# A change to a kernel

A Trainium2 kernel in raw Bass. Each change is traced through the code before it is run; then its result is given, and at the end why.

## The inputs

From the reference program:

~~~python
D_MODEL = 1024
BATCH = 1
SEQ = 256
DEPTH = 2
CTX_LEN = 256
GRID_W = 64
N_MIXERS = 4
Q_BLOCK = 128
ROPE_THETA = 10000.0
NORM_EPS = 1e-6
N_MOD = 9
D_FF = 2816
NEG_INF = -1e30
DA_QK_DIM = 64
DA_HEADS = D_MODEL // (2 * DA_QK_DIM)
DA_V_DIM = 2 * DA_QK_DIM
DA_QKV = 2 * DA_HEADS * 2 * DA_QK_DIM + DA_HEADS * DA_V_DIM
GA_HEAD_DIM = 128
GA_HEADS = D_MODEL // GA_HEAD_DIM
GA_KV_HEADS = 2
MLA_HEADS = 16
MLA_Q_RANK = 256
MLA_KV_RANK = 128
MLA_NOPE_DIM = 64
MLA_ROPE_DIM = 32
MLA_V_DIM = 64
SWA_HEAD_DIM = 64
SWA_HEADS = D_MODEL // SWA_HEAD_DIM
SWA_KV_HEADS = 2
WINDOW = 128
BAND = Q_BLOCK + 2 * WINDOW
DEPTH_2 = 1
HEAD_DIM = 64
DSA_GROUPS = ((128, 1), (512, 4), (2048, 16))
DSA_HEADS_PER_GROUP = 4
DSA_HEADS = DSA_HEADS_PER_GROUP * len(DSA_GROUPS)
MOBA_HEADS = 8
MOBA_BLOCK = 256
MOBA_TOPK = 3
MOBA_Q_CHUNK = 64
D_FF_2 = ((8 * D_MODEL // 3 + 127) // 128) * 128
DSA_WIDTH = DSA_HEADS * HEAD_DIM
MOBA_WIDTH = MOBA_HEADS * HEAD_DIM
EPS = 1e-6
NEG = -1e30
def setup_inputs(seed=0):
    out = dict(first_inputs(seed))
    for name, value in second_inputs(seed + 1).items():
        if name != "x":
            out[name + "_2"] = value
    return out
def setup_inputs(seed=0):
    import zlib
    import numpy as np
    out = dict(_drawn_inputs(seed))
    spreads = {}
    factors = {'da_subln': 4.321,
     'ga_q_norm': 8.0,
     'ga_k_norm': 8.0,
     'norm_ffn1_2': 8.0,
     'norm_mix_2': 8.0,
     'norm_ffn2_2': 23.447,
     'norm_final_2': 8.123}
    for name, (base, spread) in spreads.items():
        noise = np.random.default_rng([zlib.crc32(name.encode()), seed]).standard_normal(out[name].shape)
        drawn = base * np.exp(spread * noise) if base else spread * noise
        out[name] = __import__('jax').numpy.asarray(drawn.astype(out[name].dtype))
    for name, factor in factors.items():
        out[name] = (out[name] * factor).astype(out[name].dtype)
    return out
~~~

## The kernel

This version passes the check below. Parts that the changes do not touch are left out, as marked.

~~~python
import numpy as np
import concourse.bass as bass
import concourse.mybir as mybir
D = 1024
CH = D // 128
CTX, SEQ = 256, 256
TOK = CTX + SEQ
FULL, LAT = slice(0, TOK), slice(CTX, TOK)
DFF = 2816
FCH = DFF // 128
EPS = 1e-6
MASKED = -1e30
GRID_W = 64
THETA = 10000.0
RING = 6
AHEAD = 4
TW = 1024
# ... lines 18 to 23 left out
MODS = 9 * CH
ADA_SLOTS = 4
# ... lines 26 to 41 left out
def sub_blocks():
    spec = [("ffn", FULL, FULL, 0, 0), ("da", FULL, FULL, 0, 1), ("ffn", FULL, FULL, 0, 2),
            ("ffn", FULL, FULL, 1, 0), ("ga", FULL, LAT, 1, 1), ("ffn", LAT, LAT, 1, 2),
            ("ffn", LAT, LAT, None, 0), ("b2", LAT, LAT, None, 1), ("ffn", LAT, LAT, None, 2)]
    ada, at = {}, ADA_FIRST
    for n, body in ((0, (FCH - ADA_FREE) // 2), (2, (FCH - ADA_FREE) // 2), (3, None)):
        out_tiles = sum(ADA_OUT) if body is not None else 0
        body = body if body is not None else (2 * MODS - at) // 4
        ada[n] = (at, body, out_tiles)
        at += 4 * body + out_tiles
    assert at == 2 * MODS
    body_tiles = {"ffn": 2 * FCH, "da": 3 * DA_HEADS, "ga": 2 * GA_KV + GA_HEADS, "b2": 30 + 3 * CH}
    out, t, f, norms, sums, gated, pieces = [], 0, 0, 0, 0, 0, 0
    for n, (kind, tok_in, tok_out, layer, part) in enumerate(spec):
# ... lines 56 to 62 stand in the diff
        sums += len(halves(tok_out))
        if layer is not None:
            gated += len(halves(tok_out))
            pieces += len(b["pieces"])
        b["out_tiles"] = 3 * CH if kind == "ffn" else CH
        t = b["t_out"] + b["out_tiles"]
        f += kind == "ffn"
        out.append(b)
    cols = [TW] * t
    for b in out:
        if b["kind"] == "ffn":
# ... lines 74 to 77 left out
def out_pieces(kind, tok):
    if tok == LAT:
        return [(j, LAT, {"ffn": 4 + j % 2, "b2": j % 2, "ga": (0, 1, 4, 5)[j % 4]}[kind]) for j in range(CH)]
    first, banks = (6, (4, 5, 0, 1)) if kind == "ffn" else (2, (4, 5, 0, 1))
# ... lines 82 to 88 left out
def mixer_plan(kind, t0):
# ... lines 90 to 128 left out
    def add(op, x):
# ... lines 130 to 146 left out
        u["blocks"] = [(g, kt) for g in range(len(u["set"]["v"])) for kt in range(u["tiles"])]
# ... lines 148 to 152 left out
    def add_part(part):
# ... lines 154 to 156 left out
        it, _, k1 = part
# ... lines 158 to 161 left out
        op, it, _ = pending.pop(n)
# ... lines 163 to 166 left out
        for n, (_, _, due) in enumerate(pending):
# ... lines 168 to 181 left out
    first = [it for st in sets for it in st["items"]][:3 if kind == "ga" else 4]
# ... lines 183 to 191 left out
    for part in lead:
# ... lines 193 to 199 left out
        last = sets[-1]["s"]
# ... lines 201 to 224 left out
        for part in mine[:third]:
# ... lines 226 to 232 left out
        for part in mine[third:2 * third]:
# ... lines 234 to 248 left out
        for part in mine[2 * third:]:
# ... lines 250 to 260 left out
def build(nc, A):
    F32, F32R = mybir.dt.float32, mybir.dt.float32r
    ACT, ALU, AX = mybir.ActivationFunctionType, mybir.AluOpType, mybir.AxisListType
    BLOCKS, COLS = sub_blocks()
# ... lines 265 to 269 left out
    U0 = H0 + CH * TOK * 4
    GU0 = U0 + 2 * CH * TOK * 4
    RING0 = GU0 + 2 * FCH * TOK * 4
    MISC0 = RING0 + 2 * RING * TW * 4
    def region(start):
        at = [start]
        def take(name, shape, dt=F32):
            t = nc.alloc_sbuf_tensor_at(name, [128, *shape], dt, offset=at[0])
            at[0] += (int(np.prod(shape)) * 4 + 31) // 32 * 32
            return t
        return take, at
# ... lines 281 to 293 stand in the diff
    first_b = take("first_b", [9, D])
    take, _ = region(U0)
    sq_first = take("sq_first", [CH, TOK])
    take, _ = region(U0 + CH * TOK * 4)
    lam_t = take("lam_t", [2, DA_QK])
    take, _ = region(GU0 + (FCH - ADA_FREE) * TOK * 4)
    ada_hi = take("ada_hi", [2, D])
    take, _ = region(GU0 + (2 * FCH - ADA_FREE) * TOK * 4)
    ada_lo = take("ada_lo", [2, D])
    take, _ = region(U0 + CH * TOK * 4)
    ada_out = take("ada_out", [ADA_SLOTS, D])
    take, _ = region(GU0)
    v1 = take("v1", [4, TOK])
    take, at = region(GU0)
# ... lines 308 to 319 left out
    take, at = region(MIX0)
# ... lines 321 to 325 left out
    take, _ = region(MIX0 - (2 * SEQ + 2 * 768 + 2 * 768 + 2048) * 4)
    sig_a, sig_b, mg = take("sig_a", [2, SEQ]), take("sig_b", [2, SEQ]), take("mg", [2, SEQ])
    take, _ = region(RING0)
    w_raw, w_hi = take("w_raw", [RING, TW]), take("w_hi", [RING, TW], F32R)
    take, _ = region(RING0)
    w_lo = take("w_lo", [RING, TW], F32R)
    take, at = region(MISC0)
# ... lines 333 to 335 left out
    a_col, g_col = take("a_col", [12, CH]), take("g_col", [12, CH])
    ones = take("ones", [128])
    rstd = take("rstd", [TOK])
    sqsum = rstd
    sq = take("sq", [2, TOK])
    s_up = sq
# ... lines 342 to 346 left out
    psum = nc.alloc_psum_tensor("psum", [128, 8, 512], F32)
    PVB, SUMS, RSTD = 2, 6, 7
# ... lines 349 to 354 left out
    sem = nc.alloc_semaphore
    raw_landed = [sem(f"raw_landed{i}") for i in range(RING)]
    ada_landed = [sem(f"ada_landed{i}") for i in range(ADA_SLOTS)]
    hi_ready, lo_ready, tile_used = sem("hi_ready"), sem("lo_ready"), sem("tile_used")
    cond_in, tables_in, consts_in, dist_in = sem("cond_in"), sem("tables_in"), sem("consts_in"), sem("dist_in")
    h_in = [sem("h_low_in"), sem("h_high_in")]
    set_up = sem("set_up")
    silu_c_ready, ada_dot, m_done, coefs = sem("silu_c_ready"), sem("ada_dot"), sem("m_done"), sem("coefs")
    silu_t_ready, scale_step = sem("silu_t_ready"), sem("scale_step")
    scale_in, shift_in = [sem(f"scale_in{c}") for c in range(CH)], [sem(f"shift_in{c}") for c in range(CH)]
    first_sq, first_sum, first_rstd = sem("first_sq"), sem("first_sum"), sem("first_rstd")
    shift_sum, shift_ready = sem("shift_sum"), sem("shift_ready")
    lam_sum, lam_exp, lam_ready, lam_step = sem("lam_sum"), sem("lam_exp"), sem("lam_ready"), sem("lam_step")
    h_ready, hsq_ready, hacc_ready, hss_ready = sem("h_ready"), sem("hsq_ready"), sem("hacc_ready"), sem("hss_ready")
# ... lines 369 to 374 stand in the diff
    sqsum_zero, ymul_ready = sem("sqsum_zero"), sem("ymul_ready")
    out_ready, out_done = sem("out_ready"), sem("out_done")
    MS = {}
    for kind in ("da", "ga", "b2"):
        MS[kind] = {name: sem(f"{kind}_{name}") for name in (
            "proj_evac", "turn_ready", "turn_free0", "turn_free1", "rs_ready", "normed", "qk_ready", "s_ready", "biased",
            "max_part", "max_ready", "exp_done", "recip", "comb_part", "pc_ready", "pv_ready", "osq_ready",
            "o_evac", "on_ready", "ohi_ready", "olo_ready")}
    sig_ready, gate_part, gate_sum, mhi_ready, merged_ready = (sem("sig_ready"), sem("gate_part"), sem("gate_sum"),
                                                               sem("mhi_ready"), sem("merged_ready"))
    PAIR0, ADA0 = 2, 2
    def conds(b):
        if b["layer"] is None:
            return [(b["tok"], None)]
        both = [(slice(0, CTX), 2 * b["layer"] + 1), (LAT, 2 * b["layer"])]
        return [x for x in both if b["tok"] in (FULL, x[0])]
# ... lines 391 to 398 left out
    def u_count(b, p, c):
        return 2 * c + p + 1 if b["n"] == 0 else CH * (b["up"] + p) + c + 1
    def other(tok):
        return slice(0, CTX) if tok == LAT else LAT
    def v_count(b, p, c):
        return 2 * c + p + 1 if b["n"] == 0 else CH * (b["vp"] + p) + c + 1
    def plain_gain(b, c):
        g = COL["norm2"] + b["part"] * CH + c
        return col[:, g:g + 1]
# ... lines 408 to 413 stand in the diff
        return [i for i, (_, tok, _) in enumerate(b["pieces"]) if tok == half]
    def bank_before(b, i):
        return max((k for k in range(i) if b["pieces"][k][2] == b["pieces"][i][2]), default=None)
    def piece_end(b, i):
        j, tok, _ = b["pieces"][i]
        if b["split"] and tok == LAT:
            splits = [x for x in BLOCKS if x["split"] and x["n"] < b["n"]]
            return lat_done, sum(len(tail_of(x, LAT)) for x in splits) + tail_of(b, LAT).index(i) + 1
        parts = len(out_parts(b["kind"]))
        return tile_used, b["t_out"] + parts * (j + 1)
    LATE = {"ffn": {"m": 0, "v3": 1}, "da": {"r1": 0, "r4": 1, "m": 2, "v0": 3, "v2": 4, "v4": 5}}
# ... lines 425 to 428 left out
    def pair_bank(m):
        return PAIR_BANKS[m % 3]
# ... lines 431 to 468 left out
    def _(sp):
# ... lines 470 to 473 left out
        def load_ada(phase, n, slot):
            if n >= ADA_FIRST + ADA_SLOTS:
                sp.wait_ge(m_done, n - ADA_SLOTS + 1)
            sp.dma_start(ada_tile(phase, slot), A["ada_w"][n]).then_inc(ada_landed[slot], 16)
        def load(src, t):
            if t >= RING:
                sp.wait_ge(tile_used, t - RING + 1)
            sp.dma_start(w_raw[:, t % RING, 0:COLS[t]], src).then_inc(raw_landed[t % RING], 16)
# ... lines 482 to 493 left out
        for b in BLOCKS:
            t0 = b["t_body"]
            if b["kind"] == "ffn":
                first, body_steps, out_tiles = b["ada"]
# ... lines 498 to 500 left out
                if body_steps and t0:
                    sp.wait_ge(tile_used, t0)
# ... lines 503 to 508 left out
                for j in range(CH):
# ... lines 510 to 512 left out
                    if out_tiles and j < len(ADA_OUT):
                        sp.wait_ge(tile_used, b["t_out"])
                        sp.wait_ge(m_done, first)
                        for x in range(sum(ADA_OUT[:j]), sum(ADA_OUT[:j + 1])):
                            load_ada("output", first + x, x % ADA_SLOTS)
            elif b["kind"] == "b2":
                load_whole(A["b2_qkv"], t0, 0, RING)
                sp.wait_ge(tile_used, t0)
# ... lines 521 to 536 left out
    def _(pool):
        def rest(t):
            slot, cols = t % RING, COLS[t]
# ... lines 540 to 550 left out
    def _(act):
        logs = [0]
        scalar = nc.scalar
        def head(t):
            slot, cols = t % RING, COLS[t]
            act.wait_ge(raw_landed[slot], 16 * (t // RING + 1))
            scalar.activation(w_hi[:, slot, 0:cols], w_raw[:, slot, 0:cols], ACT.Copy).then_inc(hi_ready, 1)
        def tile_done(t):
            act.wait_ge(tile_used, t + 1)
# ... lines 560 to 564 left out
        def refill(t):
            heads_to(t + AHEAD)
        def rstd_of(out, ss, scale, ready, freed=None, log=None):
# ... lines 568 to 576 left out
            scalar.activation(out, log, ACT.Exp, scale=-0.5).then_inc(ready, 1)
        act.wait_ge(cond_in, 16)
        scalar.preload_act_table_set(SILU_SET)
        scalar.activation(silu_t[:, :, :], silu_t[:, :, :], ACT.Silu).then_inc(silu_t_ready, 1)
        for c in range(CH):
            if c % 4 == 0:
                act.wait_ge(h_in[c // 4], 16)
            scalar.activation(sq_first[:, c, :], h[:, c, :], ACT.Square).then_inc(first_sq, 1)
        def square(nb, p, tok, c):
# ... lines 586 to 588 left out
            scalar.activation(sq_of(c, tok), h[:, c, tok], ACT.Square).then_inc(hsq_ready, 1)
# ... lines 590 to 597 left out
        def u_high(nb, p, tok, c):
            if nb["raw"]:
                act.wait_ge(h_ready, CH * (nb["np"] + p) + c + 1)
                scalar.activation(u_hi[:, c, tok], h[:, c, tok], ACT.Identity, scale=plain_gain(nb, c)).then_inc(uhi_ready, 1)
                return
            act.wait_ge(v1_ready, v_count(nb, p, c))
            if nb["layer"] is None:
                scalar.activation(u_hi[:, c, tok], v1[:, c % 4, tok], ACT.Copy).then_inc(uhi_ready, 1)
            else:
                (_, m), = conds({**nb, "tok": tok})
                scalar.activation(u_hi[:, c, tok], v1[:, c % 4, tok], ACT.Identity, bias=shift_of(nb, m, c))\
                      .then_inc(uhi_ready, 1)
        def first_norm(b):
            heads_to(0)
            act.wait_ge(consts_in, 32)
            scalar.activation(silu_c[:, :, :], silu_c[:, :, :], ACT.Silu).then_inc(silu_c_ready, 1)
# ... lines 614 to 616 left out
            rstd_of(rstd[:, :], psum[:, SUMS, :], 1.0 / D, first_rstd)
            act.wait_ge(lam_sum, 2)
            scalar.activation(small[:, 4:6], small[:, 2:4], ACT.Exp).then_inc(lam_exp, 1)
            heads_to(1)
            for c in range(CH):
                act.wait_ge(shift_sum, c + 1)
                bias = COL["ada_b"] + c
                scalar.activation(mcol[:, :, c:c + 1], psum[:, SUMS + c % 2, 0:2].rearrange("p (c o) -> p c o", o=1),
                                  ACT.Identity, bias=col[:, bias:bias + 1]).then_inc(shift_ready, 1)
                act.wait_ge(shift_ready, c + 1)
# ... lines 627 to 637 stand in the diff
            def at(point):
                i = late_piece(b, point)
                if i is not None:
                    piece_square(b, i)
                if b["split"] and point in HEADS_AT:
                    heads_to(t0 + HEADS_AT[point])
            for p, tok in enumerate(halves(b["tok_out"])):
                if b["layer"] is not None:
                    rstd_y(b, p, tok)
                    for c in range(CH):
                        if nb.get("raw"):
# ... lines 649 to 654 left out
                if nb.get("raw"):
                    heads_to(t0 + 5)
                rstd_h(nb, p, tok)
                if nb["n"] < len(BLOCKS):
                    for c in range(CH if not nb["raw"] else 0):
                        u_high(nb, p, tok, c)
                        if p == 0:
                            at(f"v{c}")
                    heads_to(t0 + 5)
        def ffn_body(b):
            tok, f, t0 = b["tok"], b["f"], b["t_body"]
            scalar.preload_act_table_set(SILU_SET)
# ... lines 667 to 678 stand in the diff
            scalar.preload_act_table_set(EXP_SET)
        def output(b):
            parts, pieces = out_parts(b["kind"]), b["pieces"]
            t_end = b["t_out"] + b["out_tiles"]
            if b["split"]:
                mine = [i for i, (_, tok, _) in enumerate(pieces) if tok != halves(FULL)[1]]
                for i in mine:
                    j, tok, _ = pieces[i]
                    if tok == LAT:
                        if i == mine[-2 if b["kind"] == "ffn" else -4]:
                            heads_to(t_end - 1)
                        piece_square(b, i)
                        continue
                    for p in range(len(parts)):
                        t = b["t_out"] + len(parts) * j + p
                        tile_done(t)
                        if p == len(parts) - 1:
                            piece_square(b, i)
                        heads_to(min(t + AHEAD, t_end - 1))
                return
            nb = BLOCKS[b["n"] + 1] if b["n"] + 1 < len(BLOCKS) else END
            for i, (j, tok, _) in enumerate(pieces):
                for p in range(len(parts)):
# ... lines 702 to 707 stand in the diff
                    if nb.get("raw"):
                        u_high(nb, 0, LAT, j)
                    square(nb, 0, LAT, j)
        def mixer(b):
            kind = b["kind"]
            S = MS[kind]
            order, _, n_first = plans[kind]
            scale = {"da": DA_QK ** -0.5, "ga": GA_DIM ** -0.5, "b2": 1.0}[kind]
            normed, last_oss = 0, None
            ss_turn = {}
            def evacuate(x):
# ... lines 719 to 721 left out
                if x["norm"]:
# ... lines 723 to 726 left out
                    scalar.activation(n_sq[:, x["idx"] % 2, x["tok"]], src, ACT.Square).then_inc(S["proj_evac"], 1)
                else:
                    s = HEAD64 ** -0.5 if kind == "b2" and x["what"] == "q" else 1.0
                    scalar.activation(dst, src, ACT.Copy, scale=s).then_inc(S["proj_evac"], 1)
                refill(x["t"])
            for op, x, turn in order:
# ... lines 733 to 738 left out
                elif op == "ss":
                    act.wait_ge(S["turn_ready"], turn + 1)
                    if normed:
                        act.wait_ge(S["normed"], normed)
# ... lines 743 to 758 left out
                elif op == "T":
                    u, a, e = x
                    act.wait_ge(S["turn_ready"], turn + 1)
                    scalar.activation(probT[:, u["U"] % 2, a * 128:e * 128], psum[:, TURN[turn % 2], 0:(e - a) * 128],
                                      ACT.Copy).then_inc(turn_freed(S, turn)[0], 1)
                elif op == "O":
                    act.wait_ge(S["pv_ready"], x["last_unit"] + 1)
                    s = x["s"]
                    if kind == "da":
# ... lines 768 to 770 left out
                        scalar.activation(o_sq[:, :], psum[:, PVB, :], ACT.Square).then_inc(S["osq_ready"], 1)
                    elif kind == "ga":
                        scalar.activation(o_hi[:, s, LAT], psum[:, pv_bank(kind, s), LAT], ACT.Copy).then_inc(S["ohi_ready"], 1)
# ... lines 774 to 778 left out
                elif op == "oss":
# ... lines 780 to 782 left out
                    scalar.activation(o_hi[:, x["s"], :], o_raw[:, :], ACT.Copy).then_inc(S["ohi_ready"], 1)
        def gates(b):
            scalar.preload_act_table_set(SIG_SET)
            t0 = b["t_body"] + 30
            for j in range(CH):
                for n, sig in ((0, sig_a), (1, sig_b)):
                    tile_done(t0 + 3 * j + n)
                    scalar.activation(sig[:, j % 2, :], psum[:, 4 * (j % 2) + n, 0:SEQ], ACT.Sigmoid).then_inc(sig_ready, 1)
# ... lines 791 to 805 left out
    def _(dve):
        vec = nc.vector
# ... lines 808 to 812 left out
        for c in range(1, CH):
# ... lines 814 to 817 left out
            vec.tensor_tensor(sq_first[:, c, :] if c == CH - 1 else total, sq_first[:, 0, :] if c == 1 else total,
                              sq_first[:, c, :], ALU.add).then_inc(first_sum, 1)
# ... lines 820 to 833 left out
        def ada(tile, n, junk):
# ... lines 835 to 842 left out
            vec.tensor_scalar(mcol[:, :, n:n + 1], ada_sum[:, n % 2, :].rearrange("p (c o) -> p c o", o=1),
                              col[:, bias:bias + 1], None, ALU.add).then_inc(m_done, 1)
        def ada_tile_in(n, slot):
            dve.wait_ge(ada_landed[slot], 16 * (1 + (n - ADA_FIRST) // ADA_SLOTS))
        n_coefs = [0]
        def ada_finish(n0, n1):
            dve.wait_ge(m_done, n1)
            for layer in range(2):
                for part in range(3):
                    scale, gate = (MODS * layer + (3 * part + w) * CH for w in (1, 2))
                    pre = COL["norm_g"] + (6 * layer + 2 * part) * CH
                    post = pre + CH
                    for c in range(2):
                        n = 3 * (2 * layer + c) + part
                        if n0 < scale + CH <= n1:
                            vec.scalar_tensor_tensor(out=a_col[:, n, :], in0=mcol[:, c, scale:scale + CH], scalar=1.0,
                                                     in1=col[:, pre:pre + CH], op0=ALU.add, op1=ALU.mult).then_inc(coefs, 1)
                            n_coefs[0] += 1
                        if n0 < gate + CH <= n1:
                            vec.scalar_tensor_tensor(out=g_col[:, n, :], in0=mcol[:, c, gate:gate + CH],
                                                     scalar=1.0 if part == 1 else 0.5, in1=col[:, post:post + CH],
                                                     op0=ALU.mult, op1=ALU.mult).then_inc(coefs, 1)
# ... lines 865 to 871 left out
        def hacc(nb, p, tok, c):
# ... lines 873 to 880 left out
            vec.tensor_tensor(out, sq_of(0, tok) if c == 1 else total, sq_of(c, tok), ALU.add).then_inc(hacc_ready, 1)
        def v_part(nb, p, tok, c, r=None):
            (_, m), = conds({**nb, "tok": tok})
            vec.scalar_tensor_tensor(out=v1[:, c % 4, tok], in0=h[:, c, tok], scalar=norm_gain(nb, m, c),
                                     in1=psum[:, RSTD, tok] if r is None else r[:, tok],
                                     op0=ALU.mult, op1=ALU.mult).then_inc(v1_ready, 1)
        def u_low(nb, p, tok, c):
            (_, m), = conds({**nb, "tok": tok})
            dve.wait_ge(uhi_ready, u_count(nb, p, c))
            if nb["raw"]:
                last = vec.scalar_tensor_tensor(out=u_lo[:, c, tok], in0=h[:, c, tok], scalar=plain_gain(nb, c),
                                                in1=u_hi[:, c, tok].bitcast(F32), op0=ALU.mult, op1=ALU.subtract)
            elif nb["layer"] is None:
                last = vec.tensor_tensor(u_lo[:, c, tok], v1[:, c % 4, tok], u_hi[:, c, tok].bitcast(F32), ALU.subtract)
            else:
                last = vec.scalar_tensor_tensor(out=u_lo[:, c, tok], in0=v1[:, c % 4, tok], scalar=shift_of(nb, m, c),
                                                in1=u_hi[:, c, tok].bitcast(F32), op0=ALU.add, op1=ALU.subtract)
            last.then_inc(ulo_ready, 1)
# ... lines 899 to 916 stand in the diff
            last.then_inc(y_evac, 1)
        def transition(b, nb):
            def at(point):
                i = late_piece(b, point)
                if i is not None:
                    piece(b, i)
            for p, tok in enumerate(halves(b["tok_out"])):
                here = at if p == 0 else lambda point: None
                if b["layer"] is not None:
                    dve.wait_ge(rstd_y_ready, b["gp"] + p + 1)
                    dve.wait_ge(y_evac, b["pc"] + tail_of(b, tok)[-1] + 1)
# ... lines 928 to 944 left out
                dve.wait_ge(rstd_h_ready, nb["np"] + p + 1)
# ... lines 946 to 953 left out
        def first_norm(b):
            one_more, g = stat[:, 0, :], COL["norm_g"]
            bias = COL["ada_b"] + CH
            vec.tensor_scalar(one_more, col[:, bias:bias + CH], 1.0, None, ALU.add).then_inc(scale_step, 1)
# ... lines 958 to 980 left out
            vec.tensor_scalar(neg_lam, small[:, 6:7], -LAMBDA_INIT, None, ALU.add).then_inc(lam_ready, 1)
        def ffn_body(b):
            tok, f = b["tok"], b["f"]
            n0, first, _ = b["ada"]
            for m in range(FCH):
                j = m % 2
                if m < 2 * first:
                    for x in range(2):
                        slot = (2 * m + x) % ADA_SLOTS
                        ada_tile_in(n0 + 2 * m + x, slot)
# ... lines 991 to 1010 stand in the diff
                dve.wait_ge(ghi_ready, FCH * f + m + 1)
                vec.tensor_tensor(gu_lo[:, m, tok], s_up[:, j, tok], gu_hi[:, m, tok].bitcast(F32), ALU.subtract)\
                   .then_inc(gu_ready, 1)
        def output(b):
            n, tok = b["n"], b["tok_out"]
            if b["layer"] is None:
                nb = BLOCKS[n + 1] if n + 1 < len(BLOCKS) else END
# ... lines 1018 to 1023 stand in the diff
                        hacc(nb, 0, LAT, j - 1)
                        if nb.get("raw"):
                            u_low(nb, 0, LAT, j - 1)
                if nb.get("raw"):
                    u_low(nb, 0, LAT, CH - 1)
                return
            vec.memset(sqsum[:, tok], 0.0).then_inc(sqsum_zero, 1)
            dve.wait_ge(sqsum_zero, n + 1)
            n1 = b["ada"][0] + 4 * b["ada"][1]
            for i, (j, part, _) in enumerate(b["pieces"]):
                if b["split"] and part == halves(FULL)[1]:
# ... lines 1035 to 1042 left out
        def mixer(b):
# ... lines 1044 to 1051 left out
            def combine(u):
# ... lines 1053 to 1061 left out
                if kind != "da":
                    vec.tensor_scalar(out, prob[:, U % 2, 0:n], stat[:, U % 4, 6:7], None, ALU.mult).then_inc(S["pc_ready"], 1)
# ... lines 1064 to 1068 left out
                vec.scalar_tensor_tensor(out=out, in0=prob[:, U % 2, 512:512 + n], scalar=stat[:, U % 4, 7:8],
                                         in1=prob[:, U % 2, 0:n], op0=ALU.mult, op1=ALU.add).then_inc(S["pc_ready"], 1)
# ... lines 1071 to 1075 left out
            for op, x, turn in order:
                if op == "ss":
# ... lines 1078 to 1080 left out
                    vec.scalar_tensor_tensor(out=item_stage(x), in0=item_stage(x), scalar=gain, in1=rs[:, x["tok"]],
                                             op0=ALU.mult, op1=ALU.mult).then_inc(S["normed"], 1)
                elif op == "rot":
                    if x["norm"]:
                        dve.wait_ge(S["normed"], x["norm_n"])
# ... lines 1086 to 1089 left out
                    vec.tensor_tensor(rope_b[:, :], psum[:, TURN[turn % 2], 0:SEQ], sin, ALU.mult).then_inc(turn_freed(S, turn)[0], 1)
                    dve.wait_ge(*turn_freed(S, turn))
                    vec.tensor_tensor(latents(x), rope_a[:, :], rope_b[:, :], ALU.add).then_inc(S["qk_ready"], 1)
# ... lines 1093 to 1099 left out
                elif op == "S":
# ... lines 1101 to 1103 left out
                    if kind == "b2":
# ... lines 1105 to 1108 left out
                        for g in range(ng):
                            vec.scalar_tensor_tensor(out=sbias[:, U % 2, g * n:g * n + n], in0=dist[:, d0 + g * n:d0 + g * n + n],
                                                     scalar=slope_col(kind, x, g), in1=scores_of(kind, x)[:, g * n:g * n + n],
                                                     op0=ALU.mult, op1=ALU.add).then_inc(S["biased"], 1)
# ... lines 1113 to 1125 left out
                elif op == "O":
                    dve.wait_ge(S["pv_ready"], x["last_unit"] + 1)
                    s = x["s"]
                    if kind == "da":
# ... lines 1130 to 1132 left out
                        vec.tensor_scalar(o_raw[:, :], psum[:, PVB, :], col[:, COL["subln"]:COL["subln"] + 1],
                                          1.0 - LAMBDA_INIT, ALU.mult, ALU.mult).then_inc(S["o_evac"], 1)
# ... lines 1135 to 1145 left out
                elif op == "oss":
# ... lines 1147 to 1149 left out
                    vec.tensor_tensor(o_raw[:, :], o_raw[:, :], rs[:, :], ALU.mult).then_inc(S["on_ready"], 1)
# ... lines 1151 to 1153 left out
        def gates(b):
            t0 = b["t_body"] + 30
            for j in range(CH):
                bank = 4 * (j % 2)
                dve.wait_ge(sig_ready, 2 * j + 2)
                dve.wait_ge(tile_used, t0 + 3 * j + 3)
# ... lines 1160 to 1163 left out
                vec.tensor_tensor(mg[:, j % 2, :], sig_a[:, j % 2, :], sig_b[:, j % 2, :], ALU.add).then_inc(gate_sum, 1)
# ... lines 1165 to 1179 left out
        for c in range(CH):
            g = COL["norm2"] + 3 * CH + c
            vec.scalar_tensor_tensor(out=final[:, c, :], in0=h[:, c, LAT], scalar=col[:, g:g + 1], in1=psum[:, RSTD, LAT],
                                     op0=ALU.mult, op1=ALU.mult).then_inc(out_ready, 1)
    @block.tensor
    def _(pe):
        mm = nc.tensor.matmul
        pe.wait_ge(set_up, 2)
        def blocks(slot, out, moving, ks, first=0, start=True, stop=True, ready=None, rest_ready=None):
            for n, k in enumerate(ks):
                if ready is not None:
                    ready(k)
                w = slice((first + n) * 128, (first + n + 1) * 128)
                x_hi, x_lo = moving(k)
                mm(out, w_hi[:, slot, w], x_hi, start=start and n == 0, stop=False)
                mm(out, w_lo[:, slot, w], x_hi, start=False, stop=False)
                if rest_ready is not None:
# ... lines 1197 to 1202 stand in the diff
        def y_sum(b, p):
            tok = halves(b["tok_out"])[p]
            pe.wait_ge(yacc_ready, b["pc"] + tail_of(b, tok)[-1] + 1)
            if last_norm(b, p):
                pe.wait_ge(rstd_h_ready, last_norm(b, p))
            mm(psum[:, SUMS, tok], ones[:, :], sqsum[:, tok], start=True, stop=True).then_inc(yss_ready, 1)
        def last_norm(b, p):
            return BLOCKS[b["n"] + 1]["np"] + p
        def h_sum(nb, p, tok=None):
            tok = tok or halves(FULL)[p]
            pe.wait_ge(hacc_ready, (CH - 1) * (nb["np"] + p + 1))
            mm(psum[:, SUMS, tok], ones[:, :], sq_of(CH - 1, tok), start=True, stop=True).then_inc(hss_ready, 1)
        def normed(tok):
            return lambda k: (u_hi[:, k, tok], u_lo[:, k, tok])
        def keep_clock(bank):
            for _ in range(8):
                mm(psum[:, bank, 0:128], ones[:, :], ones[:, :], start=True, stop=True)
        def u_chunk(b, p):
            return {"ready": lambda k: pe.wait_ge(uhi_ready, u_count(b, p, k)),
                    "rest_ready": lambda k: pe.wait_ge(ulo_ready, u_count(b, p, k))}
        def first_phase(b, tiles, extra=()):
            before = BLOCKS[b["n"] - 1] if b["n"] else None
            split = before is not None and before["split"]
            parts = halves(b["tok"])
            waited = set()
            def run(p, t, bank, ks):
                if p == 0 and t not in waited:
# ... lines 1230 to 1235 stand in the diff
                if p == len(parts) - 1:
                    full = [i for i, (_, _, tok) in enumerate(tiles) if tok == b["tok"]]
                    return len(tiles) - n if n == full[-1] else 1
                return 0
            def done(last, count):
                if count:
                    last.then_inc(tile_used, count)
            if before is not None and before["layer"] is None and b["raw"]:
                for a, e in ((0, 2), (2, 4)):
                    for k in range(CH):
                        for t, bank, _ in tiles[a:e]:
                            last = run(0, t, bank, [k])
                            if k == CH - 1:
                                last.then_inc(tile_used, 1)
                return
            for a, e in ((0, 2), (2, 4)):
                if a and split:
                    pe.wait_ge(y_evac, before["pc"] + len(before["pieces"]) - 2)
# ... lines 1254 to 1265 left out
            for n, (t, bank, _) in enumerate(extra):
                if split and n == 0:
                    pe.wait_ge(y_evac, before["pc"] + len(before["pieces"]))
# ... lines 1269 to 1273 left out
            full = [(n, t, bank) for n, (t, bank, tok) in enumerate(tiles) if tok == b["tok"]]
# ... lines 1275 to 1279 left out
            for t, bank, _ in extra:
                run(1, t, bank, range(CH)).then_inc(tile_used, 1)
        def start_phase(b, tiles):
            pe.wait_ge(silu_t_ready, 1)
            pe.wait_ge(first_sum, CH - 1)
            mm(psum[:, SUMS, :], ones[:, :], sq_first[:, CH - 1, :], start=True, stop=True).then_inc(first_sum, 1)
# ... lines 1286 to 1295 left out
            def run(t, bank, tok, k):
# ... lines 1297 to 1300 left out
                if k == CH - 1:
                    last.then_inc(tile_used, 1)
# ... lines 1303 to 1315 left out
        def ffn_body(b):
            tok, t0 = b["tok"], b["t_body"]
            tiles = [(t0 + n, pair_bank(n // 2) + n % 2, tok) for n in range(6)]
            if b["n"] == 0:
                start_phase(b, tiles[:4])
            elif tok == FULL:
                first_phase(b, tiles[:4], tiles[4:])
            else:
                first_phase(b, tiles[:4])
                if b["raw"]:
                    h_sum(b, 0, LAT)
# ... lines 1327 to 1333 stand in the diff
            parts = out_parts(b["kind"])
            if b["kind"] == "ffn":
                ready = lambda k: pe.wait_ge(gu_ready, FCH * b["f"] + k + 1 + PAIR0)
                moving = lambda tok: lambda k: (gu_hi[:, k, tok], gu_lo[:, k, tok])
            elif b["kind"] == "b2":
                ready = lambda k: pe.wait_ge(merged_ready, max(k, CH - 2) + 1 + PAIR0)
                moving = lambda tok: lambda k: (mg_hi[:, k, :], mg_lo[:, k, :])
            else:
                ready = lambda k: pe.wait_ge(MS[b["kind"]]["olo_ready"], k + 1)
# ... lines 1343 to 1346 left out
            for i, (j, tok, bank) in enumerate(b["pieces"]):
                early = b["kind"] in ("da", "ga") and i < 2
                prev = bank_before(b, i)
                if prev is not None:
                    if b["layer"] is None:
                        pe.wait_ge(h_ready, CH * b["rp"] + prev + 1)
                    else:
                        pe.wait_ge(y_evac, b["pc"] + prev + 1)
                for p, (k0, k1) in enumerate(parts):
                    t = b["t_out"] + len(parts) * j + p
                    ends = p == len(parts) - 1
                    if early:
                        last = blocks(t % RING, psum[:, bank, tok], moving(tok), [CH - 1], first=CH - 1, start=False,
# ... lines 1360 to 1365 stand in the diff
                                       start=at == 0, stop=False)
                                at = hook[1]
                                run()
                        last = blocks(slot, psum[:, bank, tok], moving(tok), range(at, k1), first=at - k0,
                                      start=at == 0, stop=ends, ready=None if i else ready)
                    if not (b["split"] and tok == LAT):
                        last.then_inc(tile_used, 1)
                    elif ends:
                        last.then_inc(lat_done, 1)
        def mixer(b):
# ... lines 1376 to 1391 left out
            for op, x, turn in order:
                if op == "first":
                    first_phase(b, [(it["t"], item_bank(it, n_first), it["tok"]) for it in x])
                elif op == "proj":
                    x, k0, k1 = x
                    if x["idx"] >= n_first + 2 and k0 == 0:
                        pe.wait_ge(S["proj_evac"], x["idx"] - 1)
                    slot = split(x["t"]) if k0 == 0 else x["t"] % RING
                    last = blocks(slot, psum[:, item_bank(x, n_first), x["tok"]], normed(x["tok"]), range(k0, k1), first=k0,
                                  start=k0 == 0, stop=k1 == CH)
                    if k1 == CH:
                        last.then_inc(tile_used, 1)
# ... lines 1404 to 1408 left out
                elif op == "rot":
                    if x["norm"]:
                        pe.wait_ge(S["normed"], x["norm_n"])
# ... lines 1412 to 1414 left out
                    mm(psum[:, TURN[turn % 2], 0:SEQ], rot, latents(x), start=True, stop=True).then_inc(S["turn_ready"], 1)
# ... lines 1416 to 1480 left out
                elif op == "early":
                    d, k0, k1 = x
                    if d + k0 == 0:
                        pe.wait_ge(S["proj_evac"], n_items)
                    if kind == "b2":
# ... lines 1486 to 1488 left out
                        if k1 == CH:
                            last.then_inc(tile_used, 1)
                    else:
                        t = b["t_out"] + d
                        pe.wait_ge(S["olo_ready"], k1)
# ... lines 1494 to 1496 left out
                elif op == "oss":
                    pe.wait_ge(S["osq_ready"], x["s"] + 1)
                    turn_wait(turn)
                    mm(psum[:, TURN[turn % 2], :], ones[:, :], o_sq[:, :], start=True, stop=True).then_inc(S["turn_ready"], 1)
        def gates(b):
            t0 = b["t_body"] + 30
            branch = lambda k: (y_hi[:, k, :], y_lo[:, k, :])
            def chunk(j, early=False):
                bank = 4 * (j % 2)
                if not early:
                    pe.wait_ge(merged_ready, j + 1)
                    for n in range(2):
                        t = t0 + 3 * j + n
                        blocks(split(t), psum[:, bank + n, 0:SEQ], normed(LAT), range(CH)).then_inc(tile_used, 1)
                slot = split(t0 + 3 * j + 2)
# ... lines 1512 to 1514 left out
                blocks(slot, psum[:, bank + 3, 0:SEQ], branch, range(2, 6), first=2).then_inc(tile_used, 1)
# ... lines 1516 to 1616 left out
~~~

## The check

Each version is built for the chip and then run in the instruction-level simulator with its race detector on. The run must end, and the outputs must be finite and agree with the reference within bounds. A version can fail by a data race, a semaphore race, a deadlock, NaN or inf, wrong values, a read of memory that it has not written, or a refusal by the build. The simulator fills memory that was never written with NaN and refuses most reads of bytes that still belong to an earlier tile.

## Change 1, to the kernel above

~~~diff
--- before.py
+++ after.py
@@ -56,7 +56,8 @@
         b = {"n": n, "kind": kind, "tok": tok_in, "tok_out": tok_out, "layer": layer, "part": part,
              "t_body": t, "t_out": t + body_tiles[kind], "f": f, "ada": ada.get(n, (0, 0, 0)),
              "np": norms - 2, "up": norms, "rp": sums, "gp": gated, "pc": pieces, "split": tok_out == FULL,
-             "raw": layer is None and kind == "ffn",
+             "raw": layer is None and kind == "ffn", "wide": tok_in == LAT and kind == "ffn",
+             "wn": sum(x["wide"] for x in out),
              "vp": sum(len(halves(x["tok"])) for x in out if not x["raw"]), "rn": sum(x["raw"] for x in out),
              "pieces": out_pieces(kind, tok_out)}
         norms += len(halves(tok_in))
@@ -281,13 +282,15 @@
     take, _ = region(H0)
     h = take("h", [CH, TOK])
     take, _ = region(U0)
-    u_hi, u_lo = take("u_hi", [CH, TOK], F32R), take("u_lo", [CH, TOK], F32R)
+    u_both = take("u_both", [2, CH, TOK], F32R)
+    u_hi, u_lo = u_both[:, 0, :, :], u_both[:, 1, :, :]
     take, _ = region(U0)
     y = take("y", [CH, TOK])
     take, _ = region(U0)
     final = take("final", [CH, SEQ])
     take, _ = region(GU0)
-    gu_hi, gu_lo = take("gu_hi", [FCH, TOK], F32R), take("gu_lo", [FCH, TOK], F32R)
+    gu_both = take("gu_both", [2, FCH, TOK], F32R)
+    gu_hi, gu_lo = gu_both[:, 0, :, :], gu_both[:, 1, :, :]
     take, _ = region(GU0 + 4 * TOK * 4)
     first_a = take("first_a", [7, D])
     take, _ = region(GU0 + FCH * TOK * 4)
@@ -369,6 +372,8 @@
     lat_done = sem("lat_done")
     ln_done, rstd_h_ready, rstd_y_ready = sem("ln_done"), sem("rstd_h_ready"), sem("rstd_y_ready")
     v1_ready, uhi_ready, ulo_ready = sem("v1_ready"), sem("uhi_ready"), sem("ulo_ready")
+    low_ready, joined, h_half = sem("low_ready"), sem("joined"), sem("h_half")
+    ylow_ready = sem("ylow_ready")
     gate_scaled, up_scaled = sem("gate_scaled"), sem("up_scaled")
     silu_ready, g_ready, ghi_ready, gu_ready = sem("silu_ready"), sem("g_ready"), sem("ghi_ready"), sem("gu_ready")
     y_evac, ysq_ready, yacc_ready, yss_ready = sem("y_evac"), sem("ysq_ready"), sem("yacc_ready"), sem("yss_ready")
@@ -408,6 +413,13 @@
     def shift_of(b, m, c):
         n = MODS * b["layer"] + 3 * b["part"] * CH + c
         return mcol[:, m % 2, n:n + 1]
+    MAIN, SIDE = slice(0, SEQ), slice(SEQ, 2 * SEQ)
+    def gate_side(m):
+        return sq[:, m % 2, MAIN]
+    def up_side(m):
+        return h[:, m % 2, 0:CTX]
+    def y_side(i):
+        return sq[:, i % 2, MAIN]
     def sq_of(c, tok):
         return sq[:, c % 2, tok]
     def tail_of(b, half):
@@ -627,11 +639,20 @@
                 for p, tok in enumerate(halves(FULL)):
                     u_high(b, p, tok, c)
                 heads_to(min(c + 2, 5))
+        def piece_side(b, i):
+            act.wait_ge(*piece_end(b, i))
+            if i >= 2:
+                act.wait_ge(y_evac, b["pc"] + i - 1)
+            scalar.activation(y_side(i), psum[:, b["pieces"][i][2], SIDE], ACT.Copy).then_inc(ylow_ready, 1)
         def piece_square(b, i):
-            _, tok, bank = b["pieces"][i]
+            j, tok, bank = b["pieces"][i]
             act.wait_ge(*piece_end(b, i))
             if b["pc"] + i >= 2:
                 act.wait_ge(yacc_ready, b["pc"] + i - 1)
+            if b["wide"]:
+                act.wait_ge(y_evac, b["pc"] + i + 1)
+                scalar.activation(sq[:, i % 2, tok], y[:, j, tok], ACT.Square).then_inc(ysq_ready, 1)
+                return
             scalar.activation(sq[:, i % 2, tok], psum[:, bank, tok], ACT.Square).then_inc(ysq_ready, 1)
         def transition(b, nb):
             t0 = nb["t_body"] if nb["n"] < len(BLOCKS) else N_TILES
@@ -667,12 +688,22 @@
             for m in range(FCH):
                 gate, up, j = t0 + 2 * m, t0 + 2 * m + 1, m % 2
                 tile_done(gate)
-                if b["raw"]:
-                    act.wait_ge(gate_scaled, FCH * b["rn"] + m + 1)
+                if b["wide"]:
+                    scalar.activation(gate_side(m), psum[:, pair_bank(m), SIDE], ACT.Copy).then_inc(low_ready, 1)
+                    refill(gate)
+                    if b["raw"]:
+                        act.wait_ge(gate_scaled, FCH * b["rn"] + m + 1)
+                    else:
+                        act.wait_ge(joined, 2 * (FCH * b["wn"] + m) + 1)
                     scalar.activation(s_up[:, j, tok], s_up[:, j, tok], ACT.Silu).then_inc(silu_ready, 1)
-                else:
-                    act.wait_ge(gu_ready, FCH * f + m + 1)
-                    scalar.activation(s_up[:, j, tok], psum[:, pair_bank(m), tok], ACT.Silu).then_inc(silu_ready, 1)
+                    tile_done(up)
+                    if m >= 2:
+                        act.wait_ge(g_ready, FCH * f + m - 2 + 1 + PAIR0)
+                    scalar.activation(up_side(m), psum[:, pair_bank(m) + 1, SIDE], ACT.Copy).then_inc(low_ready, 1)
+                    refill(up)
+                    continue
+                act.wait_ge(gu_ready, FCH * f + m + 1)
+                scalar.activation(s_up[:, j, tok], psum[:, pair_bank(m), tok], ACT.Silu).then_inc(silu_ready, 1)
                 refill(gate)
                 tile_done(up)
                 refill(up)
@@ -702,6 +733,9 @@
                     t = b["t_out"] + len(parts) * j + p
                     tile_done(t)
                     if b["layer"] is not None and p == len(parts) - 1:
+                        if b["wide"]:
+                            piece_side(b, i)
+                            refill(t)
                         piece_square(b, i)
                     refill(t)
                 if b["layer"] is None:
@@ -899,18 +933,29 @@
         def residual_mul(b, p, tok, c):
             if c >= 2:
                 dve.wait_ge(h_ready, CH * (b["rp"] + p) + c - 1)
-            vec.tensor_tensor(psum[:, SUMS + c % 2, other(tok)], y[:, c, tok], psum[:, SUMS, tok], ALU.mult)\
-               .then_inc(ymul_ready, 1)
+            product = psum[:, SUMS + c % 2, other(tok)]
+            if b["wide"]:
+                (_, m), = conds(b)
+                last = vec.scalar_tensor_tensor(out=product, in0=y[:, c, tok], scalar=g_col[:, 3 * m + b["part"], c:c + 1],
+                                                in1=psum[:, SUMS, tok], op0=ALU.mult, op1=ALU.mult)
+            else:
+                last = vec.tensor_tensor(product, y[:, c, tok], psum[:, SUMS, tok], ALU.mult)
+            last.then_inc(ymul_ready, 1)
         def residual_add(b, p, tok, c):
             dve.wait_ge(ymul_ready, CH * (b["gp"] + p) + c + 1)
             vec.tensor_tensor(h[:, c, tok], psum[:, SUMS + c % 2, other(tok)], h[:, c, tok], ALU.add).then_inc(h_ready, 1)
         def piece(b, i):
             j, tok, bank = b["pieces"][i]
             dve.wait_ge(*piece_end(b, i))
+            if b["wide"]:
+                dve.wait_ge(ylow_ready, i + 1)
+                vec.tensor_tensor(y[:, j, tok], psum[:, bank, MAIN], y_side(i), ALU.add).then_inc(y_evac, 1)
             dve.wait_ge(ysq_ready, b["pc"] + i + 1)
             if b["pc"] + i:
                 dve.wait_ge(yacc_ready, b["pc"] + i)
             vec.tensor_tensor(sqsum[:, tok], sqsum[:, tok], sq[:, i % 2, tok], ALU.add).then_inc(yacc_ready, 1)
+            if b["wide"]:
+                return
             for part, m in conds({**b, "tok": tok}):
                 gate = g_col[:, 3 * m + b["part"], j:j + 1]
                 last = vec.tensor_scalar(y[:, j, part], psum[:, bank, part], gate, None, ALU.mult)
@@ -991,20 +1036,27 @@
                         ada(ada_tile("body", slot), n0 + 2 * m + x, SUMS)
                 if m == 2 * first - 1:
                     ada_finish(n0, n0 + 4 * first)
-                if b["raw"]:
-                    if m == 0:
-                        dve.wait_ge(rstd_h_ready, b["np"] + 1)
-                    dve.wait_ge(tile_used, b["t_body"] + 2 * m + 1)
+                up_out = psum[:, pair_bank(m) + 1, MAIN if b["wide"] else tok]
+                if b["wide"]:
+                    gate_out, n = psum[:, pair_bank(m), MAIN], 2 * (FCH * b["wn"] + m)
+                    dve.wait_ge(low_ready, n + 1)
                     dve.wait_ge(gu_ready, FCH * f + m - 2 + 1 + PAIR0)
-                    vec.tensor_tensor(s_up[:, j, tok], psum[:, pair_bank(m), tok], rstd[:, tok], ALU.mult)\
-                       .then_inc(gate_scaled, 1)
-                    dve.wait_ge(tile_used, b["t_body"] + 2 * m + 2)
-                    up = psum[:, pair_bank(m) + 1, tok]
-                    vec.tensor_tensor(up, up, rstd[:, tok], ALU.mult).then_inc(up_scaled, 1)
-                    dve.wait_ge(up_scaled, FCH * b["rn"] + m + 1)
+                    vec.tensor_tensor(gate_out if b["raw"] else s_up[:, j, tok], gate_out, gate_side(m), ALU.add)\
+                       .then_inc(joined, 1)
+                    if b["raw"]:
+                        if m == 0:
+                            dve.wait_ge(rstd_h_ready, b["np"] + 1)
+                        dve.wait_ge(joined, n + 1)
+                        vec.tensor_tensor(s_up[:, j, tok], gate_out, rstd[:, tok], ALU.mult).then_inc(gate_scaled, 1)
+                    dve.wait_ge(low_ready, n + 2)
+                    vec.tensor_tensor(up_out, up_out, up_side(m), ALU.add).then_inc(joined, 1)
+                    dve.wait_ge(joined, n + 2)
+                    if b["raw"]:
+                        vec.tensor_tensor(up_out, up_out, rstd[:, tok], ALU.mult).then_inc(up_scaled, 1)
+                        dve.wait_ge(up_scaled, FCH * b["rn"] + m + 1)
                 dve.wait_ge(silu_ready, FCH * f + m + 1)
                 dve.wait_ge(tile_used, b["t_body"] + 2 * m + 2)
-                vec.tensor_tensor(s_up[:, j, tok], s_up[:, j, tok], psum[:, pair_bank(m) + 1, tok], ALU.mult)\
+                vec.tensor_tensor(s_up[:, j, tok], s_up[:, j, tok], up_out, ALU.mult)\
                    .then_inc(g_ready, 1)
                 dve.wait_ge(g_ready, FCH * f + m + 1 + PAIR0)
                 vec.tensor_copy(gu_hi[:, m, tok], s_up[:, j, tok]).then_inc(ghi_ready, 1)
@@ -1018,6 +1070,10 @@
                 weight = 1.0 if b["part"] == 1 else 0.5
                 for i, (j, _, bank) in enumerate(b["pieces"]):
                     dve.wait_ge(*piece_end(b, i))
+                    if b["wide"]:
+                        vec.scalar_tensor_tensor(out=h[:, j, tok], in0=psum[:, bank, MAIN], scalar=weight,
+                                                 in1=h[:, j, tok], op0=ALU.mult, op1=ALU.add).then_inc(h_half, 1)
+                        dve.wait_ge(h_half, CH * b["rn"] + j + 1)
                     vec.scalar_tensor_tensor(out=h[:, j, tok], in0=psum[:, bank, tok], scalar=weight,
                                              in1=h[:, j, tok], op0=ALU.mult, op1=ALU.add).then_inc(h_ready, 1)
                     if j:
@@ -1197,6 +1253,18 @@
                     rest_ready(k)
                 last = mm(out, w_hi[:, slot, w], x_lo, start=False, stop=stop and n == len(ks) - 1)
             return last
+        def wide_blocks(slot, bank, both, ks, first=0, start=True, stop=True, ready=None):
+            out = psum[:, bank, :].rearrange("p (a b) -> p a b", a=2)
+            for n, k in enumerate(ks):
+                if ready is not None:
+                    ready(k)
+                w = slice((first + n) * 128, (first + n + 1) * 128)
+                x = both(k)
+                mm(out, w_hi[:, slot, w], x, start=start and n == 0, stop=False)
+                last = mm(psum[:, bank, SIDE], w_lo[:, slot, w], x[:, 0, :], start=False, stop=stop and n == len(ks) - 1)
+            return last
+        def u_pair(k):
+            return u_both[:, :, k, LAT]
         def split(t):
             pe.wait_ge(lo_ready, t + 1)
             return t % RING
@@ -1230,6 +1298,10 @@
                     waited.add(t)
                     pe.wait_ge(lo_ready, t + 1)
                 half = parts[p]
+                if b["wide"]:
+                    return wide_blocks(t % RING, bank, u_pair, ks, first=ks[0], start=ks[0] == 0, stop=ks[-1] == CH - 1,
+                                       ready=lambda k: (pe.wait_ge(uhi_ready, u_count(b, p, k)),
+                                                        pe.wait_ge(ulo_ready, u_count(b, p, k))))
                 return blocks(t % RING, psum[:, bank, half], normed(half), ks, first=ks[0], start=ks[0] == 0,
                               stop=ks[-1] == CH - 1, **u_chunk(b, p))
             def ends(n, p):
@@ -1327,7 +1399,11 @@
             for m in range(3 if tok == FULL and b["n"] else 2, FCH):
                 pe.wait_ge(g_ready, FCH * b["f"] + m)
                 for n in range(2):
-                    blocks(split(t0 + 2 * m + n), psum[:, pair_bank(m) + n, tok], normed(tok), range(CH)).then_inc(tile_used, 1)
+                    t, bank = t0 + 2 * m + n, pair_bank(m) + n
+                    if b["wide"]:
+                        wide_blocks(split(t), bank, u_pair, range(CH)).then_inc(tile_used, 1)
+                    else:
+                        blocks(split(t), psum[:, bank, tok], normed(tok), range(CH)).then_inc(tile_used, 1)
             pe.wait_ge(g_ready, FCH * b["f"] + 20 + PAIR0)
         def output(b):
             n = b["n"]
@@ -1360,6 +1436,10 @@
                                       ready=ready)
                     else:
                         slot, at = split(t), k0
+                        if b["wide"]:
+                            wide_blocks(slot, bank, lambda k: gu_both[:, :, k, LAT], range(k0, k1), start=k0 == 0, stop=ends,
+                                        ready=None if i else ready).then_inc(tile_used, 1)
+                            continue
                         for hook, run in ((y_hook, lambda: y_sum(b, 0)), (h_hook, lambda: h_sum(BLOCKS[n + 1], 0))):
                             if i in late and hook[0] == late.index(i) and k0 < hook[1] < k1:
                                 blocks(slot, psum[:, bank, tok], moving(tok), range(at, hook[1]), first=at - k0,
~~~

### Trace

1. Hunks in order.
- `sub_blocks`: adds `wide` (ffn with `tok_in == LAT`: blocks 5, 6, 8) and `wn` (0, 1, 2).
- `u_hi/u_lo` and `gu_hi/gu_lo` become halves of `u_both`, `gu_both`; same bytes.
- New semaphores `low_ready`, `joined`, `h_half`, `ylow_ready`.
- `MAIN` = 0:256, `SIDE` = 256:512; `gate_side`, `y_side` = `sq[:, ·%2, MAIN]`; `up_side` = `h[:, m%2, 0:CTX]`.
- ACT `piece_side`; wide `piece_square` squares `y`.
- ACT `ffn_body`: copies of both `SIDE` halves, Silu on `s_up`; the `gu_ready` wait leaves the wide path.
- ACT `output`: `piece_side` before `piece_square` (block 5 only).
- DVE `residual_mul` applies the gate; `piece` adds `MAIN` and `y_side`.
- DVE `ffn_body`: joins of `MAIN` and `SIDE`.
- DVE `output`: extra add of `MAIN` into `h`.
- PE `wide_blocks` in `first_phase`, `ffn_body`, `output`.

2. Arithmetic of `wide_blocks`. The first matmul writes 512 fp32 columns, one bank: `MAIN` = w_hi·x_hi, `SIDE` = w_hi·x_lo. The second adds w_lo·x_hi to `SIDE`. `MAIN + SIDE` is the three old products. `start` is set only at k = 0 on the first matmul, which writes all 512 columns; the Trainium skill, "PSUM — Partial Sum Buffer", states that such a matmul clears the bank's bits and then sets those it writes, so the rest accumulate. Both operands of a pair are `F32R` as before; `x` steps 4096 elements for `u_both` and 22·512 = 11264 for `gu_both`, both under the 16-bit step limit of 32768.

3. Do the newly used `MAIN` columns hold live data? `residual_mul` uses `psum[:, SUMS + c % 2, other(tok)]`, banks 6 and 7. Output pieces of wide blocks use banks 4, 5. `PAIR_BANKS` is left out, so whether a pair covers bank 6 or 7 cannot be read. Old LAT matmuls already took whole banks as the unit of collision and of bit clearing, so bank ownership in time does not move.

4. Counts in the body. `low_ready` and `joined` rise twice per m in wide blocks only. n = 2(22·wn + m). Block 5: m = 0 waits 1, 2; m = 21 waits 43, 44. Block 6 starts at n = 44 and waits 45; block 8 at 88, ending 132. Each semaphore has one incrementing engine, so each value names one instruction. `gate_scaled`, `up_scaled`: rn = 0, 1 for blocks 6, 8, one increment per m, unchanged. `ylow_ready` waits `i + 1` with no base; `piece_side` runs only where `layer is not None` and wide, block 5 alone, so 1..8 fits. `h_half`: block 6 waits 1..8, block 8 waits 8 + j + 1 = 9..16; block 7 is not wide and adds nothing.

5. PSUM collisions in the body. Gate bank: ACT copies `SIDE` after `tile_done(gate)`; DVE reads `MAIN` after `low_ready` n + 1; ACT no longer touches the gate bank. Up bank: ACT copy after `tile_done(up)`, DVE after `low_ready` n + 2. PE reuses the pair at m + 3 after `g_ready >= FCH*f + m + 3`; with `PAIR0` = 2 that value is the product of trip m, which follows both joins of trip m. In-place `tensor_tensor(up_out, up_out, up_side(m))` has one PSUM input operand and an fp32 PSUM write, both legal. For raw blocks the same-engine reads after writes carry `joined` n + 1, n + 2 and `up_scaled`.

6. Does ACT's write of `gate_side(m)` overrun DVE's read of `gate_side(m-2)`? No wait is printed beside it. At trip m − 2 ACT waited `joined >= 2(…+m−2)+1` (block 5) or `gate_scaled` (raw, itself after `joined` n + 1) before its Silu, so the read had completed before ACT issued trip m. For m = 0, 1: block 5 follows block 4, whose output squares into `sq[:, ·, LAT]`, disjoint columns; earlier `sq` `MAIN` users lie several blocks back. Block 6's `gate_side(0)`, `(1)` follow `y_side(6)`, `(7)` of block 5, whose DVE reads ACT waited for through `y_evac >= pc + i + 1`. Closed by those waits.

7. `up_side(m)` overwrites context columns of `h[:, 0:2]`. Block 4 has `tok_out` LAT, so after its norm input nothing printed reads `h[:, ·, 0:CTX]`; `final` reads `h[:, c, LAT]`. Reuse: `g_ready >= FCH*f + m − 2 + 1 + PAIR0` is the product of trip m − 2, after its join. For m < 2, PE's tiles of the block depend on `uhi_ready`/`ulo_ready`, which lie after the previous ffn's DVE work.

8. The dropped ACT wait on `gu_ready` guarded `s_up[:, j, LAT]`. The first writer is now DVE, with `gu_ready >= FCH*f + m − 2 + 1 + PAIR0`, the same value; ACT's Silu follows `joined`. Silu(m − 2) precedes through `silu_ready`. At m = 0, 1 `s_up` aliases `sq[:, ·, LAT]`, which `h_sum` reads on PE as `sq_of(7, tok)` = `sq[:, 1, LAT]`. For block 5 `h_sum` precedes the norm and so all tiles. For raw blocks `h_sum(b, 0, LAT)` is issued after four tiles; the first write of `s_up` stands behind `rstd_h_ready >= np + 1` at m = 0, and the join before it writes `gate_out` in PSUM, not `s_up`. That wait closes it.

9. Output of block 5. Piece i, bank 4 + i % 2: ACT copies `SIDE`, DVE waits `ylow_ready` then reads `MAIN`, increments `y_evac`; ACT waits `y_evac` pc + i + 1 and squares `y`; DVE waits `ysq_ready`. Cycle? ACT i needs `yacc_ready` pc + i − 1 (piece i − 2) and `y_evac` i; DVE i needs `ylow` i, `ysq` i. PE needs `y_evac >= pc + prev + 1`. All point back or alternate; `refill(t)` precedes the waits, and calling it twice targets the same `heads_to` bound. One `y_evac` per piece is kept by the early `return`. `y` aliases `u_hi`, read last by body tiles, which precede `piece_end`. `y_side(i)` reuse waits `y_evac` pc + i − 1, piece i − 2. The square was of the ungated value before and still is; the gate moved into `residual_mul`, where `conds(b)` for LAT gives one entry, m = 2, index 3·2 + 2 = 8, with one PSUM tensor input.

10. Output of raw blocks. `h += w·MAIN`, wait `h_half`, then `h += w·psum[:, bank, tok]` with tok = LAT = `SIDE`. The sum is complete; `h_ready` stays on the last reader of the bank, which PE waits for.

11. PE `first_phase`: `wide_blocks` waits both `uhi_ready` and `ulo_ready` before chunk k; `u_low` depends only on `uhi_ready`, no PE tile. `gu_ready` covers `gu_lo`, and `gu_hi` through `ghi_ready`.

12. Weighing. No count mismatch, cycle or unordered access was found. The riskiest new access is ACT's write of `gate_side(m)` without a local wait, closed by `act.wait_ge(joined, …)` and `gate_scaled` two trips earlier. Residual doubt lies in the builder's handling of the 3-D `F32R` matmul operands, on which the Trainium skill does not say more, and in `PAIR_BANKS`. The forecast is a pass.

Verdict before the run: it passes the check (chance of passing: 69 in 100).

### Result

The version passed the check. It also gave the right result on a Trainium2 chip.

## Why change 1 passed

A near version read memory that it had not written, or went out of bounds:

~~~text
RuntimeError: Attempt to read data for sbuf tensor u_both_52 (id: 9) accessed memory that's potentially conflicting with
  - u_hi_50 (line 278, 
~~~

From that version to this one:

~~~diff
--- before.py
+++ after.py
@@ -283,7 +283,6 @@
     h = take("h", [CH, TOK])
     take, _ = region(U0)
-    u_hi, u_lo = take("u_hi", [CH, TOK], F32R), take("u_lo", [CH, TOK], F32R)
-    take, _ = region(U0)
     u_both = take("u_both", [2, CH, TOK], F32R)
+    u_hi, u_lo = u_both[:, 0, :, :], u_both[:, 1, :, :]
     take, _ = region(U0)
     y = take("y", [CH, TOK])
@@ -291,7 +290,6 @@
     final = take("final", [CH, SEQ])
     take, _ = region(GU0)
-    gu_hi, gu_lo = take("gu_hi", [FCH, TOK], F32R), take("gu_lo", [FCH, TOK], F32R)
-    take, _ = region(GU0)
     gu_both = take("gu_both", [2, FCH, TOK], F32R)
+    gu_hi, gu_lo = gu_both[:, 0, :, :], gu_both[:, 1, :, :]
     take, _ = region(GU0 + 4 * TOK * 4)
     first_a = take("first_a", [7, D])
~~~

The change most easily breaks where `u_pair` reads `u_both[:, :, k, LAT]` and the output phase reads `gu_both[:, :, k, LAT]`. No instruction names `u_both` or `gu_both` as its output: `u_high` and `u_low` write `u_hi`, `u_lo`, and `ffn_body` writes `gu_hi`, `gu_lo`. The lines `u_hi, u_lo = u_both[:, 0, :, :], u_both[:, 1, :, :]` and their `gu_both` twin make those names views of one allocation, so writer and reader are the same tensor.

In the near version `u_hi`, `u_lo` were separate `take` calls at `region(U0)`, with `u_both` a further allocation over the same 2·8·512·4 = 32768 bytes per partition. The bytes were written as `u_hi` and read as `u_both`; the message names that pair, `u_both_52` against `u_hi_50`. The read is likely the first `wide_blocks` matmul of block 5. The rule comes from the message and the text of the check: the simulator refuses most reads through one tensor of bytes last written through another. The `gu_both` alias has the same form but was not reached (not run). The addresses coincide, so a chip would likely read correct bytes (not run).

`y` and `final` still alias `U0`; each is written under its own name before its read, as in `vec.tensor_tensor(y[:, j, tok], ...)`.

The trace in hindsight. Two remarks are false, without changing the forecast. Step 6 puts the earlier users of `sq` `MAIN` several blocks back, but block 3 writes `s_up[:, j, tok]`, the same bytes, over `FULL`, with only block 4 between. Step 9 says that `refill(t)` precedes the waits, but `piece_side` waits for `y_evac` before it; that wait is harmless because `piece_square` of piece i − 2 had already waited for the same value. Steps 4 to 10 decided it: the counts (43, 44; 45; 132; 9..16) recount correctly and the quoted waits hold. Step 1 noted that `u_hi/u_lo` become halves of `u_both`, but no step tested who writes those bytes under the name read, which is where the near version failed; step 12 ranked `gate_side(m)` riskiest instead. Step 3 rested on the left-out `PAIR_BANKS`, and its whole-bank argument does not show that `MAIN` was free, since a `start` matmul clears bits and not data; steps 6 to 8 at m = 0, 1 leaned partly on left-out transition lines. The build, the simulator pass and the chip run settle the doubt over the 3-D `F32R` operands for these inputs.

To carry over. When a change adds a joint tensor over buffers placed with `alloc_sbuf_tensor_at`, check that the instructions that write the bytes use views of that same tensor; the simulator refuses most reads through a second allocation at the same offset of bytes last written through the first.
